# A change to a kernel

A Trainium2 kernel in Tile. Each change is traced through the code before it is run; then its result is given, and at the end why.

## The reference

~~~python
import jax, jax.numpy as jnp
from jax import lax
import numpy as np
D_MODEL = 1024
BATCH = 1
SEQ = 2048
DEPTH = 1
CHUNK = 64
D_POOL = D_MODEL // 2
POOL_WINDOWS = (2, 4, 8, 16)
N_POOL_GROUPS = len(POOL_WINDOWS)
POOL_GROUP_DIM = D_POOL // N_POOL_GROUPS
D_ATTN = D_MODEL - D_POOL
N_HEADS = 8
HEAD_DIM = D_ATTN // N_HEADS
LEFT_CHUNKS = 8
BAND = LEFT_CHUNKS + 1
REL_MAX = 128
REL_MIN = CHUNK - 1
N_REL = REL_MIN + REL_MAX + 1
D_FF = 4 * D_MODEL
D_IN = D_POOL + 3 * D_ATTN
N_MOD = 6
ALPHA = (2.0 * DEPTH) ** 0.25
BETA = (8.0 * DEPTH) ** -0.25
LN_EPS = 1e-5
MASK_VALUE = -1e30
kernel_name = "hybrid_pool_chunkattn_deepnorm_adaln"
def layer_norm(x, g, b):
    x32 = x.astype(jnp.float32)
    mu = jnp.mean(x32, axis=-1, keepdims=True)
    var = jnp.mean(jnp.square(x32 - mu), axis=-1, keepdims=True)
    y = (x32 - mu) * lax.rsqrt(var + LN_EPS)
    return (y * g.astype(jnp.float32) + b.astype(jnp.float32)).astype(x.dtype)
def pool_mixer(u, w_pool, pool_scale):
    S = u.shape[1]
    u32 = u.astype(jnp.float32)
    cs = jnp.pad(jnp.cumsum(u32, axis=1), ((0, 0), (1, 0), (0, 0)))
    t = jnp.arange(S)
    outs = []
    for g, w in enumerate(POOL_WINDOWS):
        lo, hi = g * POOL_GROUP_DIM, (g + 1) * POOL_GROUP_DIM
        start = jnp.maximum(t + 1 - w, 0)
        count = (t + 1 - start).astype(jnp.float32)
        window_sum = cs[:, 1:, lo:hi] - cs[:, start, lo:hi]
        pooled = window_sum / count[None, :, None] - u32[..., lo:hi]
        outs.append(jnp.einsum('bsc,cd->bsd', pooled.astype(u.dtype), w_pool[g]))
    return jnp.concatenate(outs, axis=-1) * pool_scale
def chunked_attention(q, k, v, rel_bias):
    B, S, H, Dh = q.shape
    NC = S // CHUNK
    qc = q.reshape(B, NC, CHUNK, H, Dh)
    pad = ((0, 0), (LEFT_CHUNKS, 0), (0, 0), (0, 0), (0, 0))
    kc = jnp.pad(k.reshape(B, NC, CHUNK, H, Dh), pad)
    vc = jnp.pad(v.reshape(B, NC, CHUNK, H, Dh), pad)
    band_idx = jnp.arange(NC)[:, None] + jnp.arange(BAND)[None, :]
    kb = kc[:, band_idx].reshape(B, NC, BAND * CHUNK, H, Dh)
    vb = vc[:, band_idx].reshape(B, NC, BAND * CHUNK, H, Dh)
    scores = jnp.einsum('bnqhd,bnkhd->bnhqk', qc, kb).astype(jnp.float32) * (Dh ** -0.5)
    q_pos = jnp.arange(CHUNK) + LEFT_CHUNKS * CHUNK
    k_pos = jnp.arange(BAND * CHUNK)
    rel = jnp.clip(q_pos[:, None] - k_pos[None, :], -REL_MIN, REL_MAX) + REL_MIN
    bias = rel_bias.astype(jnp.float32)[:, rel]
    valid = jnp.repeat(band_idx >= LEFT_CHUNKS, CHUNK, axis=1)
    scores = jnp.where(valid[None, :, None, None, :], scores + bias[None, None], MASK_VALUE)
    probs = jax.nn.softmax(scores, axis=-1).astype(v.dtype)
    out = jnp.einsum('bnhqk,bnkhd->bnqhd', probs, vb)
    return out.reshape(B, S, H * Dh)
def setup_inputs(seed: int = 0) -> dict:
    key = jax.random.key(seed)
    ks = jax.random.split(key, 16)
    f32 = jnp.float32
    nrm = lambda k, shape, s: jax.random.normal(k, shape, f32) * s
    return {
        "x": nrm(ks[0], (BATCH, SEQ, D_MODEL), 1.0),
        "c": nrm(ks[1], (BATCH, D_MODEL), 1.0),
        "w_ada": nrm(ks[2], (DEPTH, D_MODEL, N_MOD * D_MODEL), 0.1 * D_MODEL ** -0.5),
        "b_ada": nrm(ks[3], (DEPTH, N_MOD * D_MODEL), 0.02),
        "w_in": nrm(ks[4], (DEPTH, D_MODEL, D_IN), D_MODEL ** -0.5),
        "w_pool": nrm(ks[5], (DEPTH, N_POOL_GROUPS, POOL_GROUP_DIM, POOL_GROUP_DIM), POOL_GROUP_DIM ** -0.5),
        "pool_scale": 1.0 + nrm(ks[6], (DEPTH, D_POOL), 0.1),
        "rel_bias": nrm(ks[7], (DEPTH, N_HEADS, N_REL), 0.1),
        "w_out": nrm(ks[8], (DEPTH, D_MODEL, D_MODEL), BETA * D_MODEL ** -0.5),
        "ln1_g": 1.0 + nrm(ks[9], (DEPTH, D_MODEL), 0.02),
        "ln1_b": nrm(ks[10], (DEPTH, D_MODEL), 0.02),
        "w_ff1": nrm(ks[11], (DEPTH, D_MODEL, D_FF), D_MODEL ** -0.5),
        "w_ff2": nrm(ks[12], (DEPTH, D_FF, D_MODEL), BETA * D_FF ** -0.5),
        "ln2_g": 1.0 + nrm(ks[13], (DEPTH, D_MODEL), 0.02),
        "ln2_b": nrm(ks[14], (DEPTH, D_MODEL), 0.02),
    }
def reference(x, c, w_ada, b_ada, w_in, w_pool, pool_scale, rel_bias, w_out,
              ln1_g, ln1_b, w_ff1, w_ff2, ln2_g, ln2_b):
    B, S, _ = x.shape
    c_act = jax.nn.silu(c)
    for l in range(DEPTH):
        mod = jnp.einsum('bd,de->be', c_act, w_ada[l]) + b_ada[l]
        sh1, sc1, g1, sh2, sc2, g2 = [m[:, None, :] for m in jnp.split(mod, N_MOD, axis=-1)]
        h = x * (1.0 + sc1) + sh1
        proj = jnp.einsum('bsd,de->bse', h, w_in[l])
        u = proj[..., :D_POOL]
        q, k, v = jnp.split(proj[..., D_POOL:], 3, axis=-1)
        q = q.reshape(B, S, N_HEADS, HEAD_DIM)
        k = k.reshape(B, S, N_HEADS, HEAD_DIM)
        v = v.reshape(B, S, N_HEADS, HEAD_DIM)
        y_pool = pool_mixer(u, w_pool[l], pool_scale[l])
        y_attn = chunked_attention(q, k, v, rel_bias[l])
        y = jnp.einsum('bse,ed->bsd', jnp.concatenate([y_pool, y_attn], axis=-1), w_out[l])
        x = layer_norm(ALPHA * x + (1.0 + g1) * y, ln1_g[l], ln1_b[l])
        h = x * (1.0 + sc2) + sh2
        f = jnp.square(jax.nn.relu(jnp.einsum('bsd,df->bsf', h, w_ff1[l])))
        f = jnp.einsum('bsf,fd->bsd', f, w_ff2[l])
        x = layer_norm(ALPHA * x + (1.0 + g2) * f, ln2_g[l], ln2_b[l])
    return x
_drawn_inputs = setup_inputs
def setup_inputs(seed=0):
    import zlib
    import numpy as np
    out = dict(_drawn_inputs(seed))
    spreads = {}
    factors = {'rel_bias': 8.0, 'ln1_g': 2.735, 'ln1_b': 2.763, 'ln2_g': 2.75, 'ln2_b': 2.873}
    for name, (base, spread) in spreads.items():
        noise = np.random.default_rng([zlib.crc32(name.encode()), seed]).standard_normal(out[name].shape)
        drawn = base * np.exp(spread * noise) if base else spread * noise
        out[name] = __import__('jax').numpy.asarray(drawn.astype(out[name].dtype))
    for name, factor in factors.items():
        out[name] = (out[name] * factor).astype(out[name].dtype)
    return out
~~~

## The kernel

This version passes the check below. Parts that the changes do not touch are left out, as marked.

~~~python
from contextlib import ExitStack
import concourse.bass as bass
import concourse.tile as tile
from concourse import mybir
from concourse._compat import with_exitstack
from concourse.masks import make_identity
F32 = mybir.dt.float32
F32R = mybir.dt.float32r
AF = mybir.ActivationFunctionType
ALU = mybir.AluOpType
T, D, H, DH, NF = 2048, 1024, 8, 64, 4096
ALPHA = 2.0 ** 0.25
EPS = 1e-5
WINDOWS = (2, 4, 8, 16)
BIG = 1e30
V_C, V_SH1, V_SC1, V_SH2, V_SC2, V_G, V_B, V_PS, V_CNT = 0, 8, 16, 24, 32, 40, 48, 56, 60
NV = 60 + 64
@with_exitstack
def trunk_layer(ctx: ExitStack, tc: tile.TileContext, xT, x, wada1, wada2, vecs, rows, win, wpT, wout,
                bias, w1, w2, out):
    nc = tc.nc
    PS, DR = bass.MemoryType.PSUM, bass.MemoryType.DRAM
    ctx.enter_context(tc.manual_schedule())
    const = ctx.enter_context(tc.tile_pool(name="const", bufs=1))
    stream = ctx.enter_context(tc.tile_pool(name="stream", bufs=1))
    dram = ctx.enter_context(tc.tile_pool(name="scratch", bufs=1, space=DR))
    yS = [dram.tile([8, 128, 8, 128], F32, name=f"yS{i}") for i in range(2)]
    kS = [dram.tile([64, 2, 512], F32R, name=f"kS{i}") for i in range(8)]
    vS = [dram.tile([128, 4, 2, 128], F32R, name=f"vS{i}") for i in range(4)]
    woS = dram.tile([4, 128, 1024], F32, name="woS")
    gS = [dram.tile([1, 1024], F32, name=f"gS{i}") for i in range(2)]
    hS = dram.tile([128, 8, 1024], F32, name="hS")
    xS = [dram.tile([1024, 1024], F32, name=f"xS{i}") for i in range(2)]
    ident = const.tile([128, 128], F32, name="ident")
    make_identity(nc, ident)
    ones = const.tile([128, 1], F32, name="ones")
    nc.vector.memset(ones, 1.0)
    mhalf = const.tile([128, 1], F32, name="mhalf")
    nc.gpsimd.memset(mhalf, -0.5)
    vec = const.tile([128, NV], F32, name="vec")
    nc.sync.dma_start(vec, vecs)
    mod1 = const.tile([128, 8, 2], F32, name="mod1")
    mods = const.tile([128, 2, 8], F32, name="mods")
    small = ctx.enter_context(tc.tile_pool(name="small", bufs=2))
    def split(hl_h, hl_l, src, low):
        nc.scalar.copy(hl_h, src)
        low.tensor_sub(hl_l, src, hl_h.bitcast(F32))
    class Stream:
        def __init__(self):
            self.items, self.raw, self.hl = [], {}, {}
            self.n_dma = self.n_split = 0
        def add(self, src, low, mul=None, dst=None):
            self.items.append((src, low, mul, dst))
            return len(self.items) - 1
        def dma_to(self, i):
            while self.n_dma <= min(i, len(self.items) - 1):
                r = stream.tile([128, 1024], F32, name="raw", tag="raw", bufs=2)
                nc.sync.dma_start(r, self.items[self.n_dma][0])
                self.raw[self.n_dma] = r
                self.n_dma += 1
        def split_to(self, i):
            for _ in self.split_some(i):
                pass
        def split_some(self, i):
            while self.n_split <= min(i, len(self.items) - 1):
                j = self.n_split
                self.n_split += 1
                self.dma_to(j)
                r = self.raw.pop(j)
                _, low, mul, dst = self.items[j]
                if mul is not None:
                    mul(r)
                hl = dst() if dst else stream.tile([128, 2, 1024], F32R, name="hl", tag="hl", bufs=3)
# ... lines 74 to 78 left out
        def get(self, i, ahead=2):
            if ahead is not None:
                self.split_to(i + ahead)
            return self.hl.pop(i)
    st = Stream()
    FIRST = ("A0", "V0", "U0")
    ORDER = [["A1", "U1", "A2", "V1", "A3", "U2", "A4", "V2", "A5", "U3", "A6", "V3", "A7"],
             ["A0", "V0", "A1", "U2", "A2", "V1", "A3", "U3", "A4", "V2", "A5", "A6", "V3", "A7", "U0", "U1"]]
    PAIRS = ((0, "V3", "A7"), (1, "A0", "V0"), (1, "U0", "U1"))
# ... lines 88 to 92 left out
    late = {}
# ... lines 94 to 101 left out
                def mul(r, n=n):
                    r3 = r.rearrange("p (k c) -> p k c", k=2)
                    nc.vector.tensor_mul(r3, r3, late["g2"][:, None, n * 512:n * 512 + 512].to_broadcast([128, 2, 512]))
# ... lines 105 to 107 left out
    bigp = tc.tile_pool(name="big", bufs=1, side="right")
    big = bigp.__enter__()
    hT = big.tile([128, 2, 8, 1024], F32R, name="hT", tag="big")
    e = small.tile([128, 8], F32, name="e")
    cs = const.tile([128, 8], F32, name="cs")
# ... lines 113 to 118 left out
    psL = tc.tile_pool(name="psL", bufs=1, space=PS)
    psR = tc.tile_pool(name="psR", bufs=1, space=PS, side="right")
    pp, pr = psL.__enter__(), psR.__enter__()
    def dbank():
        return pp.tile([128, 512], F32, name="d", tag="d", bufs=3)
    def wide(tag):
        return (pr if tag == "S" else pp).tile([128, 1024], F32, name=tag, tag=tag, bufs=1)
    def narrow(w=512):
        return pr.tile([128, w], F32, name="pv", tag="pv", bufs=1)
    adap = tc.tile_pool(name="ada", bufs=1)
    ada = adap.__enter__()
    NF0 = len(FIRST)
    wf = ada.tile([128, 2, 8, NF0, 128], F32R, name="wf")
# ... lines 132 to 135 left out
    def load0(k):
        wr = ada.tile([128, NF0, 128], F32, name="wr", bufs=3)
        for j, name in enumerate(FIRST):
            nc.sync.dma_start(wr[:, j, :], win[where[name[0]] + int(name[1]), :, k * 128:k * 128 + 128])
        sc = ada.tile([128, 8, 128], F32, name="sc", bufs=3)
        nc.sync.dma_start(sc, wada1[8 + k])
        sh = ada.tile([128, 8, 128], F32, name="sh", bufs=3)
        nc.sync.dma_start(sh, wada1[k])
        xk = ada.tile([128, 1024], F32, name="xk", bufs=3)
        nc.sync.dma_start(xk, xT[k, :, 0:1024])
        ld[k] = (wr, sh, sc, xk)
    def low0(k):
        nc.vector.tensor_sub(hT[:, 1, k, :], ld[k][3], hT[:, 0, k, :].bitcast(F32))
    def dense0(k):
        for c in range(NF0):
            for tb in range(2):
                for i, (a, b) in enumerate(((0, 0), (1, 0), (0, 1))):
                    nc.tensor.matmul(first[c, tb], wf[:, a, k, c, :], hT[:, b, k, tb * 512:tb * 512 + 512],
                                     start=(k == 0 and i == 0), stop=(k == 7 and i == 2))
    def early0(k):
        wr, sh, sc, xk = ld[k]
        nc.gpsimd.tensor_mul(sc, sc, cs[:, :, None].to_broadcast([128, 8, 128]))
        split(wf[:, 0, k], wf[:, 1, k], wr, nc.gpsimd)
    load0(0)
    load0(1)
    early0(0)
    for k in range(8):
# ... lines 163 to 165 left out
        ac = ada.tile([128, 3, 128], F32, name="ac", bufs=2)
        for j in range(2):
            nc.vector.tensor_scalar(ac[:, j, :], sh[:, j, :], cs[:, j:j + 1], None, op0=ALU.mult)
        for j in range(2, 8):
            nc.vector.scalar_tensor_tensor(ac[:, j % 2, :], sh[:, j, :], cs[:, j:j + 1], ac[:, j % 2, :],
                                           op0=ALU.mult, op1=ALU.add)
        nc.vector.reduce_sum(ac[:, 2, :], sc.rearrange("p k c -> p c k"), axis=mybir.AxisListType.X)
        pm = wide("T")
        nc.tensor.matmul(pm[:, 0:1], ac[:, 0, :], ones, start=True, stop=False)
        nc.tensor.matmul(pm[:, 0:1], ac[:, 1, :], ones, start=False, stop=True)
        nc.tensor.matmul(pm[:, 1:2], ac[:, 2, :], ones, start=True, stop=True)
        if k:
            low0(k - 1)
# ... lines 179 to 182 left out
        nc.scalar.activation(xk, xk, AF.Identity, bias=mod1[:, k, 0:1], scale=mod1[:, k, 1:2])
        nc.scalar.copy(hT[:, 0, k, :], xk)
    low0(7)
    st.split_to(1)
    dense0(7)
    adap.__exit__(None, None, None)
    attnp = tc.tile_pool(name="attn", bufs=1)
    ap = attnp.__enter__()
    uh = ap.tile([128, 4, 16], F32, name="uh")
    nc.gpsimd.memset(uh, 0.0)
    later, clock = [], [0]
    def after(n, f):
        later.append((clock[0] + n, f))
    def tick(n=1):
        clock[0] += n
        while later and later[0][0] <= clock[0]:
            later.pop(0)[1]()
    def flush():
        while later:
            later.pop(0)[1]()
    def xr_tile():
        return ap.tile([128, 512], F32, name="xr", tag="xr", bufs=4)
    def h_pieces(tb):
        c0, cols = 1024 + tb * 512, slice(tb * 512, tb * 512 + 512)
        rs = {}
        def load(k):
            rs[k] = xr_tile()
            nc.sync.dma_start(rs[k], xT[k, :, c0:c0 + 512])
        for k in range(4):
            load(k)
        yield
        for k in range(10):
            if k < 8:
                r = rs[k]
                nc.gpsimd.tensor_scalar(r, r, mod1[:, k, 1:2], mod1[:, k, 0:1], op0=ALU.mult, op1=ALU.add)
            if 1 <= k < 9:
                nc.scalar.copy(hT[:, 0, k - 1, cols], rs[k - 1])
            if k >= 2:
                nc.vector.tensor_sub(hT[:, 1, k - 2, cols], rs.pop(k - 2), hT[:, 0, k - 2, cols].bitcast(F32))
                if k + 2 < 8:
                    load(k + 2)
            if k < 7 or k == 9:
                yield
    Qt, Kt, Vt = {}, {}, {}
    def alloc(hf, kind, idx):
        if kind == "A":
            Qt[hf, idx] = ap.tile([128, 1024], F32R, name="q", bufs=2)
            Kt[hf, idx] = kk = ap.tile([128, 2, 1536], F32R, name="k", bufs=2)
            if hf:
                for s in range(2):
                    nc.sync.dma_start(kk[64 * s:64 * s + 64, :, 0:512].bitcast(F32), kS[idx].bitcast(F32))
        elif kind == "V":
            Vt[hf, idx] = vv = ap.tile([128, 12, 2, 128], F32R, name="v", bufs=2)
            if hf:
                nc.sync.dma_start(vv[:, 0:4].bitcast(F32), vS[idx].bitcast(F32))
    def evac(hf, kind, idx, tb, ps, bank):
        cols = slice(tb * 512, tb * 512 + 512)
        if kind == "A":
# ... lines 241 to 248 left out
            nc.vector.tensor_sub(kk[64:128, 1, kc], ps[64:128], kk[64:128, 0, kc].bitcast(F32))
            def copy():
                nc.sync.dma_start(kk[0:64, :, kc].bitcast(F32), kk[64:128, :, kc].bitcast(F32))
                if hf == 0 and tb == 1:
                    nc.sync.dma_start(kS[idx].bitcast(F32), kk[64:128, :, kc].bitcast(F32))
            after(12, copy)
        elif kind == "V":
            vv = Vt[hf, idx]
            vt = ap.tile([128, 512], F32, name="vt", bufs=1)
# ... lines 258 to 269 left out
        else:
            wd = WINDOWS[idx]
            flush()
            u = ap.tile([128, 528], F32, name="u", bufs=1)
# ... lines 274 to 276 left out
            ws = [ap.tile([128, 528], F32, name=f"ws{i}", bufs=1) for i in range(2)]
            cur, lo, sh, i = u, 0, 1, 0
            while sh < wd:
# ... lines 280 to 282 left out
                for _ in range(3):
                    yield
            pl = ws[i][:, 16:528]
            for _ in range(20 - 3 * (idx + 1)):
                yield
            if hf == 0 and tb == 0:
                nc.vector.tensor_mul(cur[:, 16:32], cur[:, 16:32], vec[:, V_CNT + 16 * idx:V_CNT + 16 * idx + 16])
            nc.vector.scalar_tensor_tensor(pl, cur[:, 16:528], 1.0 / wd, u[:, 16:528], op0=ALU.mult,
                                           op1=ALU.subtract)
            after(12, lambda: nc.sync.dma_start(
                yS[hf][tb * 4:tb * 4 + 4, :, idx, :].rearrange("t p c -> p t c"),
                pl.rearrange("p (t c) -> p t c", t=4)))
    def run(g):
        for _ in g:
            pass
    done, pend = set(), []
    def both(c, name):
        for tb in range(2):
            yield from evac(0, name[0], int(name[1]), tb, first[c, tb], dbank)
    for c, name in enumerate(FIRST):
        alloc(0, name[0], int(name[1]))
        g = both(c, name)
        pend.append((g, (0, name), name[0]))
    scored, valued = [0], [0]
    def finish_evacs(n=1):
        kinds = set()
        for p in list(pend):
            if p[2] in kinds:
                continue
            kinds.add(p[2])
            if next(p[0], "end") == "end":
                pend.remove(p)
                if p[1]:
                    done.add(p[1])
    def wout_half(t, n, k, yc, ps):
        cols = slice(n * 512, n * 512 + 512)
        for i, (a, b) in enumerate(((0, 0), (0, 1), (1, 0))):
            nc.tensor.matmul(ps, yc[:, a, k, :], hT[:, b, k, cols], start=(k == 0 and i == 0), stop=(k == 7 and i == 2))
    def blocks():
        for hf in range(2):
            names = list(ORDER[hf])
            while names:
                group = [names.pop(0)]
                if names and (hf, group[0], names[0]) in PAIRS:
                    group.append(names.pop(0))
                for tb in range(2):
                    for name in group:
                        yield hf, name, tb
    def dense():
        w, open_, side = {}, [], iter(())
        for hf, name, tb in blocks():
            kind, idx = name[0], int(name[1])
            while tb == 0 and ((kind == "A" and scored[0] < 8 * (hf * 8 + idx - 1)) or (
                    kind == "V" and valued[0] < 16 * (hf * 4 + idx - 1))):
                yield "blocked"
            item = a_items[hf, name]
            if tb == 0:
                st.split_to(item)
                w[name] = st.get(item, None).rearrange("p a (k c) -> p a k c", k=8)
                alloc(hf, kind, idx)
                open_.append(item)
            prep = st.split_some(open_[0] + 2)
            if (hf, name, tb) in ((0, "V3", 1), (1, "A0", 0), (1, "A0", 1), (1, "U0", 1)):
                run(side)
                side = iter(()) if (hf, name, tb) == (1, "A0", 1) else wo_pieces(0) if name == "U0" else h_pieces(hf)
                next(side, None)
            ps = dbank()
            n = 0
            for k in range(8):
                for a, b in ((0, 0), (0, 1), (1, 0)):
                    nc.tensor.matmul(ps, w[name][:, a, k, :], hT[:, b, k, tb * 512:tb * 512 + 512],
                                     start=(n == 0), stop=(n == 23))
                    n += 1
                    yield
                if k in (2, 4, 6):
                    next(prep, None)
                if k % 2:
                    next(side, None)
            if tb:
                open_.remove(item)
            run(prep)
            pend.append((evac(hf, kind, idx, tb, ps, dbank), (hf, name) if tb else None, kind))
        run(side)
        side = wo_pieces(1)
        next(side)
        for t in range(3):
            st.split_to(yi[2])
            y3.append(st.get(yi[t], None).rearrange("p a (k c) -> p a k c", k=8))
            p3.append(dbank())
            for k in range(8):
                wout_half(t, 0, k, y3[t], p3[t])
                yield
                next(side, None)
        run(side)
    y3, p3 = [], []
    rest = [31 * 48 - 24]
    dn = dense()
    def step(n, evacs=True):
        for i in range(n):
            tick()
            if evacs:
                finish_evacs()
                if i % 2:
                    finish_evacs()
            got = next(dn, "end")
            rest[0] -= got is None
            if got == "end":
                for _ in range(n - i):
                    if evacs:
                        finish_evacs()
                    tick()
                return 0
            if got == "blocked":
                return n - i
        return 0
    def ensure(hf, name):
        while (hf, name) not in done:
            step(1)
    def extras(part, xr_tile, xa_tile):
        jobs = []
        def ada_job(v, what, k, n, box):
            def load():
                box[k, n] = xr_tile()
                c = v * 1024 + n * 512
                nc.sync.dma_start(box[k, n], wada2[k, :, c:c + 512])
            def work():
                if (k, n) == (0, 0):
                    box["xa"] = xa_tile()
                xa, r = box["xa"][:, n * 512:n * 512 + 512], box.pop((k, n))
                if k == 0:
                    nc.vector.tensor_scalar(xa, r, cs[:, 0:1], None, op0=ALU.mult)
                else:
                    nc.vector.scalar_tensor_tensor(xa, r, cs[:, k:k + 1], xa, op0=ALU.mult, op1=ALU.add)
            return load, work
        def row_job(gi, n, box):
            def load():
                box["b", n] = xr_tile()
                nc.sync.dma_start(box["b", n][0:1, :], rows[gi:gi + 1, n * 512:n * 512 + 512])
            def work():
                ps, xa = dbank(), box["xa"][:, n * 512:n * 512 + 512]
                nc.tensor.matmul(ps[0:1, :], ones, xa, start=True, stop=True)
                nc.vector.scalar_tensor_tensor(xa[0:1], ps[0:1, :], 1.0, box.pop(("b", n))[0:1, :], op0=ALU.add,
                                               op1=ALU.add)
                after(8, lambda: nc.sync.dma_start(gS[gi][:, n * 512:n * 512 + 512], xa[0:1]))
            return load, work
        def col_job(m, vb, box):
            def work():
                ps, xa = dbank(), box["xa"]
                for j in range(8):
                    nc.tensor.matmul(ps[:, j:j + 1], xa[:, j * 128:j * 128 + 128], ones, start=True, stop=True)
                nc.vector.scalar_tensor_tensor(mods[:, m, :], ps[:, 0:8], float(m), vec[:, vb:vb + 8],
                                               op0=ALU.add, op1=ALU.add)
            return (lambda: None), work
        def pool_job(g, n, box):
            def load():
                box[g, n] = xr_tile()
                nc.sync.dma_start(box[g, n], wout[g, :, n * 512:n * 512 + 512])
                if n == 0:
                    box["wp", g] = ap.tile([128, 128], F32, name="wp", bufs=2)
                    nc.sync.dma_start(box["wp", g], wpT[g])
            def scale():
                r = box[g, n]
                nc.gpsimd.tensor_scalar(r, r, vec[:, V_PS + g:V_PS + g + 1], 1.0, op0=ALU.mult, op1=ALU.mult)
            def work():
                if n == 0:
                    box["o"] = xa_tile()
                ps, o = dbank(), box["o"][:, n * 512:n * 512 + 512]
                nc.tensor.matmul(ps, box["wp", g], box.pop((g, n)), start=True, stop=True)
                nc.scalar.copy(o, ps)
                after(8, lambda: nc.sync.dma_start(woS[g, :, n * 512:n * 512 + 512], o))
            return (load, scale), ((lambda: None), work)
        for v, what in enumerate(("g1", "sh2", "sc2", "g2")):
            if (0, 1, 1, 2)[v] != part:
                continue
            box = {}
            for k in range(8):
                for n in range(2):
                    jobs.append(ada_job(v, what, k, n, box))
            if what[0] == "g":
                for n in range(2):
                    jobs.append(row_job(0 if what == "g1" else 1, n, box))
            else:
                jobs.append(col_job(0 if what == "sh2" else 1, V_SH2 if what == "sh2" else V_SC2, box))
        box = {}
        if part == 0:
            for g in range(4):
                for n in range(2):
                    jobs += pool_job(g, n, box)
        left[part] = len(jobs) + 2
        for i in range(len(jobs) + 2):
            yield
            left[part] -= 1
            if i < len(jobs):
                jobs[i][0]()
            if i >= 2:
                jobs[i - 2][1]()
    left = {}
    xa_tile = lambda: ap.tile([128, 1024], F32, name="xa", tag="xa", bufs=1)
    ex = [extras(p, xr_tile, xa_tile) for p in range(2)]
    for g in ex:
        next(g)
    units = [(hf, h, i) for hf in range(2) for h in range(8) for i in range(8)]
    PTt = ap.tile([128, 2, 6, 256], F32R, name="PT")
    for a in range(2):
        nc.gpsimd.memset(PTt[:, a, 5, 0:128].bitcast(F32), 0.0)
        nc.gpsimd.memset(PTt[:, a, 0, 128:256].bitcast(F32), 0.0)
    biases, P, ysb = {}, {}, {}
    def load_bias(hf, h):
        b = ap.tile([128, 640], F32, name="bias", bufs=2)
        nc.sync.dma_start(b, bias[h])
        biases[hf, h] = b
    def prepare_bias(hf, h):
        b = biases[hf, h]
        nc.gpsimd.tensor_scalar(b, b, -1.0, 1.0, op0=ALU.mult, op1=ALU.mult)
        nc.gpsimd.memset(b[0:64, 576:640], BIG)
        nc.gpsimd.memset(b[64:128, 0:64], BIG)
    def scores(n):
        hf, h, i = units[n]
# ... lines 501 to 503 left out
        S = wide("S")
        np_ = 2 if w > 512 else 1
        wp = w // np_
        q, k = Qt[hf, h], Kt[hf, h]
        for p in range(np_):
# ... lines 509 to 511 left out
        s = ap.tile([128, 640], F32, name="s", bufs=4)
        m = small.tile([128, 2], F32, name="m", bufs=4)
# ... lines 514 to 519 left out
    def normalise(n):
        s, m, nk = P[n]
        nc.vector.reciprocal(m[:, 1:2], m[:, 1:2])
        nc.gpsimd.tensor_scalar(s[:, 0:nk * 128], s[:, 0:nk * 128], m[:, 1:2], 1.0, op0=ALU.mult, op1=ALU.mult)
    def transposes(n):
        hf, h, i = units[n]
        s, m, nk = P.pop(n)
        e = i % 2
        t = wide("T")
        for j in range(nk):
            nc.tensor.transpose(t[:, j * 128:j * 128 + 128], s[:, j * 128:j * 128 + 128], ident)
        return t, e, nk
    def probs(t, e, nk):
        lo = e + 5 - nk
        src = t[:, 0:nk * 128].rearrange("p (j q) -> p j q", j=nk)
        oh = PTt[:, 0, lo:lo + nk, e * 128:e * 128 + 128]
        ol = PTt[:, 1, lo:lo + nk, e * 128:e * 128 + 128]
        nc.scalar.copy(oh, src)
        nc.vector.tensor_sub(ol, src, oh.bitcast(F32))
    def values(n):
        hf, h, i = units[n]
        gi = hf * 8 + i
        lo = 4 - min(gi, 4)
        pv = narrow(256)
        v = Vt[hf, h // 2]
        tot = 2 * (6 - lo)
        c = 0
        for sl in range(lo, 6):
            for a in range(2):
                nc.tensor.matmul(pv, v[:, i + sl, h % 2, :], PTt[:, a, sl, :], start=(c == 0), stop=(c == tot - 1))
                c += 1
        return pv
    def combine(n, pv):
        hf, h, i = units[n]
        if i == 0:
            ysb[hf, h] = ap.tile([64, 1024], F32, name="y", bufs=1)
        yl = ap.tile([64, 256], F32, name="yl", bufs=1)
        y = ysb[hf, h]
        nc.scalar.copy(yl, pv[64:128])
        nc.vector.tensor_add(y[:, i * 128:i * 128 + 256], pv[0:64], yl)
        if i == 6:
            def store():
                nc.sync.dma_start(yS[hf][:, (h % 2) * 64:(h % 2) * 64 + 64, 4 + h // 2, :].rearrange("t p c -> p t c"),
                                  y.rearrange("p (t c) -> p t c", t=8))
            after(12, store)
    grow = []
    def wo_pieces(n):
        if n == 0:
            run(ex[1])
            flush()
            grow.append(xa_tile())
            nc.sync.dma_start(grow[0], gS[0].to_broadcast([128, 1024]))
        cols = slice(n * 512, n * 512 + 512)
        rs = {}
        def load(k):
            rs[k] = xr_tile()
            nc.sync.dma_start(rs[k], (woS[k] if k < 4 else wout[k])[:, cols])
        for k in range(4):
            load(k)
        yield
        for k in range(8):
            r = rs.pop(k)
            nc.vector.tensor_mul(r, r, grow[0][:, cols])
            split(hT[:, 0, k, cols], hT[:, 1, k, cols], r, nc.vector if k % 2 else nc.gpsimd)
            if k + 4 < 8:
                load(k + 4)
            yield
    NU = len(units)
    load_bias(0, 0)
# ... lines 589 to 591 left out
    LA = 3
    debt = 0.0
    for n in range(-LA, NU + 2):
        m = n + LA
        if m < NU:
            hf, h, i = units[m]
            if i == 0:
                ensure(hf, f"A{h}")
                flush()
            if i == 3 and m + 5 < NU:
                load_bias(*units[m + 5][:2])
            if i == 5 and m + 3 < NU:
                prepare_bias(*units[m + 3][:2])
            scores(m)
            scored[0] = m + 1
        if 0 <= m - 1 < NU:
            normalise(m - 1)
        if n < 0:
            step(4)
            continue
        debt += 15 * 48 / 64.0 if n < 64 else max(rest[0] - debt, 0) / max(NU + 1 - n, 1)
        quota = min(int(debt), 16)
        debt -= quota
        debt += step(quota // 2, False)
        t = transposes(n) if n < NU else None
        pv = None
        if 2 <= n and n % 2 == 0:
            hf, h, i = units[n - 2]
            if i == 0:
# ... lines 621 to 623 left out
        if t:
            probs(*t)
        if pv is not None:
            combine(n - 2, pv)
        if n < NU:
            debt += step(quota - quota // 2)
        if n < 46 or 72 <= n < 114:
            part, until = (0, 46) if n < 46 else (1, 114)
            if left[part] >= until - n or not any(p[2] != "U" for p in pend):
                next(ex[part], None)
    while step(1) or pend:
        pass
    run(dn)
    flush()
    attnp.__exit__(None, None, None)
    h2p = ctx.enter_context(tc.tile_pool(name="h2", bufs=1))
    h2 = h2p.tile([128, 2, 8, 1024], F32R, name="h2")
    rowp = ctx.enter_context(tc.tile_pool(name="rows", bufs=1))
    def row(src, name):
        r = rowp.tile([128, 1024], F32, name=name, tag=name)
        nc.sync.dma_start(r, src.to_broadcast([128, 1024]))
        return r
    ln = ctx.enter_context(tc.tile_pool(name="ln", bufs=1))
    xt = {}
    def load_x(t):
        xt[t] = ln.tile([128, 1024], F32, name="xt", bufs=2)
        nc.sync.dma_start(xt[t], x[t * 128:t * 128 + 128, :])
    load_x(0)
    load_x(1)
    ag = row(rows[2:3], "r1")
    ab = row(rows[3:4], "r2")
    nc.gpsimd.tensor_scalar(ag, ag, ALPHA, 1.0, op0=ALU.mult, op1=ALU.mult)
    nc.gpsimd.tensor_scalar(ab, ab, ALPHA, 1.0, op0=ALU.mult, op1=ALU.mult)
    a2 = const.tile([128, 8], F32, name="a2")
    b2 = const.tile([128, 8], F32, name="b2")
    nc.vector.tensor_mul(a2, vec[:, V_G:V_G + 8], mods[:, 1, :])
    nc.vector.tensor_mul(b2, vec[:, V_B:V_B + 8], mods[:, 1, :])
    nc.vector.tensor_add(b2, b2, mods[:, 0, :])
    def norm(z, n):
        s6 = small.tile([128, 2, 6], F32, name="s6", bufs=3)
        for i in range(2):
            nc.vector.bn_stats(s6[:, i, :], z[:, i * 512:i * 512 + 512])
        mv = small.tile([128, 4], F32, name="mv", bufs=3)
        nc.vector.bn_aggr(mv[:, 0:2], s6)
        nc.gpsimd.tensor_scalar(mv[:, 1:2], mv[:, 1:2], EPS, 1.0, op0=ALU.add, op1=ALU.mult)
        nc.gpsimd.tensor_tensor(mv[:, 2:3], mv[:, 1:2], mhalf, op=ALU.pow)
        nc.gpsimd.tensor_scalar(mv[:, 3:4], mv[:, 0:1], mv[:, 2:3], -1.0, op0=ALU.mult, op1=ALU.mult)
        nc.scalar.activation(n, z, AF.Identity, bias=mv[:, 3:4], scale=mv[:, 2:3])
    ex.append(extras(2, lambda: ln.tile([128, 512], F32, name="r", bufs=3),
                     lambda: ln.tile([128, 1024], F32, name="xa", bufs=1)))
    n_tiles = {}
    def ln1_tail(t):
        n = n_tiles.pop(t)
        pt = wide("S" if t % 2 and t < 15 else "T")
        for k in range(8):
            nc.tensor.transpose(pt[:, k * 128:k * 128 + 128], n[:, k * 128:k * 128 + 128], ident)
        h = ln.tile([128, 8, 128], F32, name="h", bufs=1)
        for k in range(8):
            nc.scalar.activation(h[:, k, :], pt[:, k * 128:k * 128 + 128], AF.Identity, bias=b2[:, k:k + 1],
                                 scale=a2[:, k:k + 1])
        if t < 8:
            cols = slice(t * 128, t * 128 + 128)
            split(h2[:, 0, :, cols], h2[:, 1, :, cols], h, nc.vector)
        else:
            nc.sync.dma_start(hS[:, :, (t - 8) * 128:(t - 7) * 128], h)
        yield
        nc.gpsimd.tensor_mul(n, n, ag)
        nc.gpsimd.tensor_add(n, n, ab)
        nc.sync.dma_start(xS[t // 8][(t % 8) * 128:(t % 8) * 128 + 128, :], n)
    def residual(t, n, ps):
        cols = slice(n * 512, n * 512 + 512)
        z = xt[t]
        nc.vector.scalar_tensor_tensor(z[:, cols], z[:, cols], ALPHA, ps, op0=ALU.mult, op1=ALU.add)
    def ln1_head(t):
        n_tiles[t] = ln.tile([128, 1024], F32, name="n", bufs=3)
        norm(xt.pop(t), n_tiles[t])
        if t + 2 < 16:
            load_x(t + 2)
    s3 = wide("S")
    q3 = [s3[:, 0:512], s3[:, 512:1024], narrow()]
    for t in range(3):
        for k in range(8):
            wout_half(t, 1, k, y3[t], q3[t])
        if t < 2:
            residual(t, 0, p3[t])
            st.split_to(yi[3 + t])
    for t in range(3):
        if t == 2:
            residual(t, 0, p3[t])
        residual(t, 1, q3[t])
        ln1_head(t)
    late["h2"] = h2
    slots = sorted([(t, 0) for t in range(3, 16)] + [(6, 1), (13, 1)])
    tails = {s: u for u, s in enumerate(slots)}
    for t in range(3, 16):
        yc = st.get(yi[t]).rearrange("p a (k c) -> p a k c", k=8)
        for n in range(2):
            ps = dbank()
            for k in range(8):
                wout_half(t, n, k, yc, ps)
            residual(t, n, ps)
            tail = ln1_tail(tails[t, n]) if (t, n) in tails else ()
            for _ in tail:
                if n:
                    break
        ln1_head(t)
        run(tail)
        for _ in range(2 if t < 14 else 0):
            next(ex[2], None)
        tick(12)
        if t == 12:
            run(ex[2])
            flush()
            late["g2"] = row(gS[1], "r0")
    bigp.__exit__(None, None, None)
    ffp = ctx.enter_context(tc.tile_pool(name="ff", bufs=1, side="right"))
    l2g = row(rows[4:5], "r1")
    l2b = row(rows[5:6], "r2")
    psR.__exit__(None, None, None)
    pf, turn = [ctx.enter_context(tc.tile_pool(name="psF0", bufs=1, space=PS, side="right"))], [0]
    def fbank():
        i = turn[0] % 8
        turn[0] += 1
        return pf[i >= 3].tile([128, 512], F32, name="f", tag="f", bufs=(3, 5)[i >= 3])
    fT = ffp.tile([128, 2, 4, 1024], F32R, name="fT")
    acc = ffp.tile([128, 8, 1024], F32, name="acc")
    todo = []
    def background():
        if todo:
            todo.pop(0)()
    def load_acc(b, t):
        nc.sync.dma_start(acc[:, t, :], xS[b][t * 128:t * 128 + 128, :])
    outs, lns = {}, {}
    def stats(t, z, halves=(0, 1)):
        if 0 in halves:
            lns[t] = (small.tile([128, 2, 6], F32, name="s6", bufs=3), small.tile([128, 4], F32, name="mv", bufs=3))
        s6, mv = lns[t]
        for i in halves:
            nc.vector.bn_stats(s6[:, i, :], z[:, i * 512:i * 512 + 512])
        if 1 in halves:
            nc.vector.bn_aggr(mv[:, 0:2], s6)
            nc.gpsimd.tensor_scalar(mv[:, 1:2], mv[:, 1:2], EPS, 1.0, op0=ALU.add, op1=ALU.mult)
            nc.gpsimd.tensor_tensor(mv[:, 2:3], mv[:, 1:2], mhalf, op=ALU.pow)
    def ln2(t, halves=1):
        mv = lns.pop(t)[1]
        outs[t] = n = ln.tile([128, 1024], F32, name="n", bufs=3)
        parts = [slice(i * 1024 // halves, (i + 1) * 1024 // halves) for i in range(halves)]
        for c in parts:
            nc.vector.scalar_tensor_tensor(n[:, c], acc[:, t, c], mv[:, 0:1], l2g[:, c], op0=ALU.subtract,
                                           op1=ALU.mult)
        yield None
        for c in parts:
            nc.vector.scalar_tensor_tensor(n[:, c], n[:, c], mv[:, 2:3], l2b[:, c], op0=ALU.mult, op1=ALU.add)
            yield c
    def ln2_wide(t):
        mv = lns.pop(t)[1]
        outs[t] = n = ln.tile([128, 1024], F32, name="n", bufs=3)
# ... lines 781 to 790 left out
    def put(b, t):
        nc.sync.dma_start(out[b * 1024 + t * 128:b * 1024 + t * 128 + 128, :], outs.pop(t))
    def ff2(b, c, bank, t, n, j, w):
        for k in range(2):
            tk = slice(t * 128, t * 128 + 128)
            for i, (p, q) in enumerate(((0, 0), (0, 1), (1, 0))):
                nc.tensor.matmul(bank, fT[:, p, 2 * j + k, tk], w[:, q, k, :],
                                 start=(j == 0 and k == 0 and i == 0), stop=(j == 1 and k == 1 and i == 2))
    def add(t, n, bank):
        cols = slice(n * 512, n * 512 + 512)
        nc.vector.tensor_add(acc[:, t, cols], acc[:, t, cols], bank)
    hr = {}
    def load_h(k):
        hr[k] = ln.tile([128, 1024], F32, name="xt", bufs=2)
        nc.sync.dma_start(hr[k], hS[:, k, :])
    def split_h(k):
        split(h2[:, 0, k, :], h2[:, 1, k, :], hr.pop(k), nc.vector)
        if k + 2 < 8:
            load_h(k + 2)
    for t in range(8):
        load_acc(0, t)
    for b in range(2):
        for c in range(8):
            for f in range(4):
                w = st.get(f_items[b, c, "1", f]).rearrange("p a (k c) -> p a k c", k=8)
                for tb in range(2):
# ... lines 817 to 823 left out
                    r = ln.tile([128, 512], F32, name="r", bufs=3)
# ... lines 825 to 829 left out
                    if (b, c, f, tb) == (0, 0, 1, 0):
                        psL.__exit__(None, None, None)
                        pf.append(ctx.enter_context(tc.tile_pool(name="psF1", bufs=1, space=PS)))
# ... lines 833 to 855 left out
                    def back(t):
                        def go():
                            if t < 8:
                                stats(t, acc[:, t, :])
                            if 1 <= t <= 8:
                                run(ln2(t - 1))
                            if t >= 2:
                                load_acc(1, t - 2)
                                put(0, t - 2)
                        return go
# ... lines 866 to 869 left out
                def finish(t):
                    cols = next(fin[t], None)
                    if cols:
                        r0 = b * 1024 + t * 128
                        nc.sync.dma_start(out[r0:r0 + 128, cols], outs[t][:, cols])
# ... lines 875 to 887 left out
_OUT = (2048, 1024)
def kernel(x, c, w_ada, b_ada, w_in, w_pool, pool_scale, rel_bias, w_out, ln1_g, ln1_b, w_ff1, w_ff2,
# ... lines 890 to 907 left out
    rows = np.stack([ba[2048:3072], ba[5120:6144], ln1_g, ln1_b, ln2_g, ln2_b])
# ... lines 909 to 927 left out
    args = [nc.dram_tensor(f"in_{n}_dram", v.shape, F32, kind="ExternalInput").ap() for n, v in arrays.items()]
    args.append(nc.dram_tensor("out_0_dram", _OUT, F32, kind="ExternalOutput").ap())
# ... lines 930 to 934 left out
~~~

## The check

Each version is built for the chip and then run in the instruction-level simulator with its race detector on. The run must end, and the outputs must be finite and agree with the reference within bounds. A version can fail by a data race, a semaphore race, a deadlock, NaN or inf, wrong values, a read of memory that it has not written, or a refusal by the build. The simulator fills memory that was never written with NaN and refuses most reads of bytes that still belong to an earlier tile. Tile gives a tile its slot at its first write; tiles of one tag take their slots in the order in which the code first writes them, while other ready work may be reordered; a deadlock over slots is found when the kernel is built.

## Change 1, to the kernel above

~~~diff
--- before.py
+++ after.py
@@ -27,8 +27,8 @@
     yS = [dram.tile([8, 128, 8, 128], F32, name=f"yS{i}") for i in range(2)]
     kS = [dram.tile([64, 2, 512], F32R, name=f"kS{i}") for i in range(8)]
     vS = [dram.tile([128, 4, 2, 128], F32R, name=f"vS{i}") for i in range(4)]
-    woS = dram.tile([4, 128, 1024], F32, name="woS")
-    gS = [dram.tile([1, 1024], F32, name=f"gS{i}") for i in range(2)]
+    woS = dram.tile([8, 128, 1024], F32, name="woS")
+    gS = dram.tile([1, 1024], F32, name="gS")
     hS = dram.tile([128, 8, 1024], F32, name="hS")
     xS = [dram.tile([1024, 1024], F32, name=f"xS{i}") for i in range(2)]
     ident = const.tile([128, 128], F32, name="ident")
@@ -190,6 +190,8 @@
     ap = attnp.__enter__()
     uh = ap.tile([128, 4, 16], F32, name="uh")
     nc.gpsimd.memset(uh, 0.0)
+    square = ap.tile([128, 128], F32, name="square")
+    nc.gpsimd.memset(square, 1.0)
     later, clock = [], [0]
     def after(n, f):
         later.append((clock[0] + n, f))
@@ -318,6 +320,7 @@
         cols = slice(n * 512, n * 512 + 512)
         for i, (a, b) in enumerate(((0, 0), (0, 1), (1, 0))):
             nc.tensor.matmul(ps, yc[:, a, k, :], hT[:, b, k, cols], start=(k == 0 and i == 0), stop=(k == 7 and i == 2))
+            yield
     def blocks():
         for hf in range(2):
             names = list(ORDER[hf])
@@ -370,8 +373,7 @@
             y3.append(st.get(yi[t], None).rearrange("p a (k c) -> p a k c", k=8))
             p3.append(dbank())
             for k in range(8):
-                wout_half(t, 0, k, y3[t], p3[t])
-                yield
+                yield from wout_half(t, 0, k, y3[t], p3[t])
                 next(side, None)
         run(side)
     y3, p3 = [], []
@@ -415,15 +417,18 @@
                     nc.vector.scalar_tensor_tensor(xa, r, cs[:, k:k + 1], xa, op0=ALU.mult, op1=ALU.add)
             return load, work
         def row_job(gi, n, box):
+            p = 128 if gi == 0 else 1
             def load():
                 box["b", n] = xr_tile()
-                nc.sync.dma_start(box["b", n][0:1, :], rows[gi:gi + 1, n * 512:n * 512 + 512])
+                b = rows[gi:gi + 1, n * 512:n * 512 + 512]
+                nc.sync.dma_start(box["b", n][0:p, :], b.to_broadcast([p, 512]) if gi == 0 else b)
             def work():
                 ps, xa = dbank(), box["xa"][:, n * 512:n * 512 + 512]
-                nc.tensor.matmul(ps[0:1, :], ones, xa, start=True, stop=True)
-                nc.vector.scalar_tensor_tensor(xa[0:1], ps[0:1, :], 1.0, box.pop(("b", n))[0:1, :], op0=ALU.add,
+                nc.tensor.matmul(ps[0:p, :], ones if gi else square, xa, start=True, stop=True)
+                nc.vector.scalar_tensor_tensor(xa[0:p], ps[0:p, :], 1.0, box.pop(("b", n))[0:p, :], op0=ALU.add,
                                                op1=ALU.add)
-                after(8, lambda: nc.sync.dma_start(gS[gi][:, n * 512:n * 512 + 512], xa[0:1]))
+                if gi:
+                    after(8, lambda: nc.sync.dma_start(gS[:, n * 512:n * 512 + 512], xa[0:1]))
             return load, work
         def col_job(m, vb, box):
             def work():
@@ -433,23 +438,27 @@
                 nc.vector.scalar_tensor_tensor(mods[:, m, :], ps[:, 0:8], float(m), vec[:, vb:vb + 8],
                                                op0=ALU.add, op1=ALU.add)
             return (lambda: None), work
-        def pool_job(g, n, box):
+        def wo_job(k, n, box):
+            cols = slice(n * 512, n * 512 + 512)
             def load():
-                box[g, n] = xr_tile()
-                nc.sync.dma_start(box[g, n], wout[g, :, n * 512:n * 512 + 512])
-                if n == 0:
-                    box["wp", g] = ap.tile([128, 128], F32, name="wp", bufs=2)
-                    nc.sync.dma_start(box["wp", g], wpT[g])
+                box[k, n] = xr_tile()
+                nc.sync.dma_start(box[k, n], wout[k, :, cols])
+                if k < 4 and n == 0:
+                    box["wp", k] = ap.tile([128, 128], F32, name="wp", bufs=2)
+                    nc.sync.dma_start(box["wp", k], wpT[k])
             def scale():
-                r = box[g, n]
-                nc.gpsimd.tensor_scalar(r, r, vec[:, V_PS + g:V_PS + g + 1], 1.0, op0=ALU.mult, op1=ALU.mult)
+                r = box[k, n]
+                if k < 4:
+                    nc.gpsimd.tensor_scalar(r, r, vec[:, V_PS + k:V_PS + k + 1], 1.0, op0=ALU.mult, op1=ALU.mult)
+                else:
+                    nc.gpsimd.tensor_mul(r, r, box["xa"][:, cols])
             def work():
-                if n == 0:
-                    box["o"] = xa_tile()
-                ps, o = dbank(), box["o"][:, n * 512:n * 512 + 512]
-                nc.tensor.matmul(ps, box["wp", g], box.pop((g, n)), start=True, stop=True)
-                nc.scalar.copy(o, ps)
-                after(8, lambda: nc.sync.dma_start(woS[g, :, n * 512:n * 512 + 512], o))
+                r = box.pop((k, n))
+                if k < 4:
+                    ps = dbank()
+                    nc.tensor.matmul(ps, box["wp", k], r, start=True, stop=True)
+                    nc.vector.tensor_mul(r, ps, box["xa"][:, cols])
+                after(8, lambda: nc.sync.dma_start(woS[k, :, cols], r))
             return (load, scale), ((lambda: None), work)
         for v, what in enumerate(("g1", "sh2", "sc2", "g2")):
             if (0, 1, 1, 2)[v] != part:
@@ -463,11 +472,10 @@
                     jobs.append(row_job(0 if what == "g1" else 1, n, box))
             else:
                 jobs.append(col_job(0 if what == "sh2" else 1, V_SH2 if what == "sh2" else V_SC2, box))
-        box = {}
         if part == 0:
-            for g in range(4):
+            for k in range(8):
                 for n in range(2):
-                    jobs += pool_job(g, n, box)
+                    jobs += wo_job(k, n, box)
         left[part] = len(jobs) + 2
         for i in range(len(jobs) + 2):
             yield
@@ -562,24 +570,19 @@
                 nc.sync.dma_start(yS[hf][:, (h % 2) * 64:(h % 2) * 64 + 64, 4 + h // 2, :].rearrange("t p c -> p t c"),
                                   y.rearrange("p (t c) -> p t c", t=8))
             after(12, store)
-    grow = []
     def wo_pieces(n):
-        if n == 0:
-            run(ex[1])
-            flush()
-            grow.append(xa_tile())
-            nc.sync.dma_start(grow[0], gS[0].to_broadcast([128, 1024]))
+        run(ex[1])
+        flush()
         cols = slice(n * 512, n * 512 + 512)
         rs = {}
         def load(k):
             rs[k] = xr_tile()
-            nc.sync.dma_start(rs[k], (woS[k] if k < 4 else wout[k])[:, cols])
+            nc.sync.dma_start(rs[k], woS[k, :, cols])
         for k in range(4):
             load(k)
         yield
         for k in range(8):
             r = rs.pop(k)
-            nc.vector.tensor_mul(r, r, grow[0][:, cols])
             split(hT[:, 0, k, cols], hT[:, 1, k, cols], r, nc.vector if k % 2 else nc.gpsimd)
             if k + 4 < 8:
                 load(k + 4)
@@ -609,7 +612,7 @@
         if n < 0:
             step(4)
             continue
-        debt += 15 * 48 / 64.0 if n < 64 else max(rest[0] - debt, 0) / max(NU + 1 - n, 1)
+        debt += 15 * 48 / 64.0 if n < 64 else max(rest[0] - debt, 0) / max(NU - n, 1)
         quota = min(int(debt), 16)
         debt -= quota
         debt += step(quota // 2, False)
@@ -703,7 +706,7 @@
     q3 = [s3[:, 0:512], s3[:, 512:1024], narrow()]
     for t in range(3):
         for k in range(8):
-            wout_half(t, 1, k, y3[t], q3[t])
+            run(wout_half(t, 1, k, y3[t], q3[t]))
         if t < 2:
             residual(t, 0, p3[t])
             st.split_to(yi[3 + t])
@@ -720,7 +723,7 @@
         for n in range(2):
             ps = dbank()
             for k in range(8):
-                wout_half(t, n, k, yc, ps)
+                run(wout_half(t, n, k, yc, ps))
             residual(t, n, ps)
             tail = ln1_tail(tails[t, n]) if (t, n) in tails else ()
             for _ in tail:
@@ -734,7 +737,7 @@
         if t == 12:
             run(ex[2])
             flush()
-            late["g2"] = row(gS[1], "r0")
+            late["g2"] = row(gS, "r0")
     bigp.__exit__(None, None, None)
     ffp = ctx.enter_context(tc.tile_pool(name="ff", bufs=1, side="right"))
     l2g = row(rows[4:5], "r1")
~~~

### Trace

1. Hunks in order.
 - `woS` grows from 4 to 8 rows of [128, 1024]. `gS` becomes one [1, 1024] DRAM tile.
 - `square`, a [128, 128] F32 tile of ones, joins the `ap` pool.
 - `wout_half` becomes a generator with a `yield` after each matmul. `dense` uses `yield from`, and the later callers use `run(...)`.
 - `row_job` uses `p = 128` for gi 0 and `p = 1` for gi 1. Only gi 1 stores to `gS`.
 - `pool_job` becomes `wo_job(k, n, box)` for k in 0..7. It scales or multiplies in an `xr` tile and stores to `woS[k]`.
 - The second `box = {}` is removed, and the job list uses `range(8)`.
 - `wo_pieces` loses `grow` and the multiply by it, and loads only `woS`.
 - The quota divisor becomes `NU - n`, and `late["g2"] = row(gS, "r0")`.

2. `wout_half`. Does any caller now create a generator and never drain it? `dense` has `yield from wout_half(t, 0, k, y3[t], p3[t])`, and the two later calls are `run(wout_half(...))`. All 24 matmuls of each half are issued. The `start` and `stop` flags are unchanged, with start at k=0, i=0 and stop at k=7, i=2.

3. The step budget. `rest = [31 * 48 - 24]` is 1464. The blocks number 2·(13+16) = 58 at 24 yields each, which is 1392. The wout part now yields 3·8·3 = 72, so the sum is 1464 and agrees. At n = NU the divisor is `max(0, 1)` and at NU+1 it is `max(-1, 1)`, so no division by zero occurs. `while step(1) or pend` and `run(dn)` drain the remainder.

4. `row_job` for gi = 0. The stationary operand `square` is [128, 128] and the moving operand is `xa` [128, 512], so every output row holds the column sum over the partitions. The output is [128, 512] F32, which is 2 KiB, one bank as the Trainium skill's PSUM page requires for one matmul. The `scalar_tensor_tensor` reads one PSUM tensor and one SBUF tensor, and that page allows one PSUM input. The bias row is spread by `b.to_broadcast([p, 512])` on a DRAM access pattern, so all 128 rows of the `xr` tile are written. `xa` is overwritten after the matmul reads it, and Tile tracks that write-after-read. It then holds 1 + g1 in all partitions.

5. `box` sharing. Which dictionary does `wo_job` receive? For part 0 only v = 0 passes `(0, 1, 1, 2)[v] != part`; the other passes `continue` before `box = {}`. So `box` is g1's and holds "xa". Can keys (k, n) collide with those of `ada_job`? The ada jobs have indices 0..15 and the last is popped at i = 17. Row works run at i = 18 and 19. The first wo load is at i = 18, with its scale at i = 20. No collision arises, and `xa` is complete before the first scale reads it.

6. `wo_job` operands. For k < 4, `nc.vector.tensor_mul(r, ps, box["xa"][:, cols])` has one PSUM input, and its output `r` is the SBUF tile that the matmul has read. For k ≥ 4, `nc.gpsimd.tensor_mul` touches SBUF only. Both are legal, and `k`, `n` and `cols` are bound per call.

7. Number of jobs in part 0. There are 16 ada jobs and 2 row jobs. `jobs += wo_job(k, n, box)` extends the list by two entries for each of 16 pairs, giving 32. The total is 50, and `left[0] = len(jobs) + 2 = 52`. Before the change the total was 16 + 2 + 16 = 34, giving 36.

8. Who advances `ex[0]`? The priming loop `for g in ex: next(g)` stops at the first `yield`, before any job body. After that the printed caller is
 `if n < 46 or 72 <= n < 114:` with `part, until = (0, 46) if n < 46 else (1, 114)` and one `next(ex[part], None)` per trip.
 Trips with n < 0 `continue` earlier. So `ex[0]` receives at most one call for each n in 0..45, which is 46 calls.

9. Are 46 calls enough? At n = 0, `left` is 52 ≥ 46, so a body runs. At n = 20, `left` is 32 ≥ 26. At n = 45, `left` is 7 ≥ 1. Every trip advances, and 46 bodies run, i = 0..45. Bodies 46..51 remain. The old count of 36 fitted in 46 trips; 52 does not.

10. Which work is lost? Body i runs `jobs[i - 2][1]()`, so the last work run is index 43. Pair q = 2k + n has its scale at 18 + 2q and its work at 19 + 2q. Index 43 is q = 12, which is (6, 0), so that one completes. Lost are indices 44 to 49: (6, 1), (7, 0) and (7, 1). The tile for (6, 1) is loaded at i = 44 and never used further.

11. Is there a later drain? `wo_pieces` has `run(ex[1])`, and the out-projection loop has `run(ex[2])`. No printed line runs `ex[0]` again. `flush()` empties only `later`, where the stores of the lost works were never queued. Lines 589 to 591, before the loop, are left out. Six advances of `ex[0]` hidden there would repair the count, but no printed line shows any, and the old 36 needed none.

12. The reader. `nc.sync.dma_start(rs[k], woS[k, :, cols])` runs for k = 0..7 in both halves. `wo_pieces(0)` reads `woS[7, :, 0:512]`, which has no writer. `wo_pieces(1)` reads columns 512:1024 of rows 6 and 7, also without a writer. Earlier code read `wout[k]` for these rows, so the missing work mattered to nobody. The simulator's NaN fill therefore enters `rs[7]`, passes through `split` into `hT[:, :, 7, 0:512]`, and the matmul at k = 7 spreads it into every output row of that half.

13. Remaining places. `row(gS, "r0")` reads a [1, 1024] tile that row jobs of part 2 fill with two stores, queued by `after(8, ...)` and emitted at the latest by `flush()` after `run(ex[2])`; this closes. For `xr` slots (4 buffers), wo loads come every second trip; a tile loaded at i has its store queued at i + 3, and its slot is wanted again at i + 8, so at about eleven ticks a trip the store is emitted first. `square` adds 512 bytes per partition, which is small, and no total can be formed.

14. Weighing. The uncovered three half rows of `woS` are certain on every schedule if the hidden lines do not advance `ex[0]`, and nothing else found precedes them. The read is of DRAM inside a live tile, so the expected first symptom is NaN carried from the fill into the out-projection, rather than a refusal over an earlier tile's bytes. A report as a never-written read is the nearest alternative. The forecast is failure by NaN.

Verdict before the run: it produces NaN or inf (chance of passing: 9 in 100).

### Result

The version produced NaN or inf.

~~~text
NonfiniteError: woS_79 has 65536 nan elements, 100%
~~~

## Trying a fix

Steps 9 to 12 found it: 46 advances serve the 52 bodies of `ex[0]`, so three half rows of `woS` are never stored. The 65536 NaN elements, 100%, of `woS_79` are one such read, `woS[k, :, cols]`, 128 by 512.

~~~diff
--- before.py
+++ after.py
@@ -631,8 +631,9 @@
         if n < NU:
             debt += step(quota - quota // 2)
-        if n < 46 or 72 <= n < 114:
-            part, until = (0, 46) if n < 46 else (1, 114)
+        if n < 44 or 72 <= n < 114:
+            part, until = (0, 44) if n < 44 else (1, 114)
             if left[part] >= until - n or not any(p[2] != "U" for p in pend):
-                next(ex[part], None)
+                for _ in range(2 if n < 8 else 1):
+                    next(ex[part], None)
     while step(1) or pend:
         pass
~~~

Eight trips run two bodies and 36 run one: 52, the last at n = 43, long before `ex[1]` claims the single `xa` slot. The doubled bodies 0 to 15 only load and accumulate, so they take no PSUM bank, and `xr` slots keep their order. Last stores come out before `h_pieces` should need those slots. The risk is that row and pool works move earlier against pending evacuations of the three `d` banks; a pass is likely. Chance of passing: 85 in 100.

The patched version passed the check.

The run confirms that 52 bodies in 44 trips store every half row of `woS` in time. It does not test the doubled advance apart from the narrower window, and the version was not run on a chip. The patch cures the fault and keeps the whole change. It gives up the even pace of the first eight trips. `wo_pieces` still runs only `ex[1]`, and a `run(ex[0])` there would come too late to guard the count against later growth: the works left over multiply by `box["xa"]`, and `ex[1]`, which is advanced from trip 72, writes its own tile earlier in the code; that first write needs the single `xa` slot, which the works left over would still hold, so a deadlock over slots at the build is likely. A drain of `ex[0]` has to come before that write.

## Why change 1 failed

The deciding rule comes from the code: a generator runs only as far as it is advanced, and `flush()` emits only stores that a body has already queued. Before the change, 36 bodies fitted in 46 trips, and rows 4 to 7 were read from the input `wout`. On a chip the same stores would be missing, and the kernel would read half rows that it never wrote (inferred, not run).

The trace in hindsight. The forecast was right, and by the real cause. Steps 7 to 10 decided it. Step 12 is false in "the missing work mattered to nobody": the earlier code had no missing work, since all its bodies ran and no job for rows 4 to 7 existed. Step 12's spread of NaN through `hT`, and step 14's "carried from the fill into the out-projection", were not seen; the message names `woS` itself. Step 11 left open whether lines before the loop advance the generator; the result settles that they do not complete it. It also settles step 14's alternative: NaN was reported, not a never-written read. The patched version changed only the trips and the advances in them, and passed, which bears out the count.

To carry over. When a change adds jobs to a generator that a loop advances once per trip, recount its bodies against the trips in the window. Bodies that do not fit need more advances, by more per trip or a wider window, or a drain, before the first read of what they store and, under `manual_schedule` as here, before the first write of another tile that needs the single slot of a tile that they use.
